# A change to a kernel

A Trainium2 kernel in Tile. Each change is traced through the code before it is run; then its result is given, and at the end why.

## The inputs

From the reference program:

~~~python
D_MODEL = 2048
BATCH = 1
SEQ = 256
DEPTH = 1
CHUNK = 64
HG_HEADS = 8
HG_DK = 128
HG_DV = 128
HG_WIDTH = HG_HEADS * HG_DV
AT_HEADS = 16
AT_DH = 64
AT_WIDTH = AT_HEADS * AT_DH
LEFT_CHUNKS = 8
BAND = (LEFT_CHUNKS + 1) * CHUNK
REL_CLIP = 256
N_REL = 2 * REL_CLIP + 1
D_FF = 4 * D_MODEL
N_BRANCH = 2
EPS = 1e-6
D_IN = 4 * HG_WIDTH + 3 * AT_WIDTH + N_BRANCH * D_MODEL
SPLIT_POINTS = (HG_WIDTH, 2 * HG_WIDTH, 3 * HG_WIDTH, 4 * HG_WIDTH,
                4 * HG_WIDTH + AT_WIDTH, 4 * HG_WIDTH + 2 * AT_WIDTH, 4 * HG_WIDTH + 3 * AT_WIDTH)
kernel_name = "hybrid_hgrn2_chunkattn_gated_block"
_drawn_inputs = setup_inputs
def setup_inputs(seed: int = 0) -> dict:
    key = jax.random.key(seed)
    ks = jax.random.split(key, 13)
    f32 = jnp.float32
    x = jax.random.normal(ks[0], (BATCH, SEQ, D_MODEL), f32)
    w_in = jax.random.normal(ks[1], (DEPTH, D_MODEL, D_IN), f32) * D_MODEL ** -0.5
    lb_logits = jax.random.normal(ks[2], (DEPTH + 1, HG_WIDTH), f32)
    hg_norm_w = 1.0 + 0.02 * jax.random.normal(ks[3], (DEPTH, HG_DV), f32)
    rel_bias = 0.1 * jax.random.normal(ks[4], (DEPTH, AT_HEADS, N_REL), f32)
    w_branch_a = jax.random.normal(ks[5], (DEPTH, HG_WIDTH, D_MODEL), f32) * HG_WIDTH ** -0.5
    w_branch_b = jax.random.normal(ks[6], (DEPTH, AT_WIDTH, D_MODEL), f32) * AT_WIDTH ** -0.5
    w_out = jax.random.normal(ks[7], (DEPTH, D_MODEL, D_MODEL), f32) * D_MODEL ** -0.5
    norm_mix_w = 1.0 + 0.02 * jax.random.normal(ks[8], (DEPTH, D_MODEL), f32)
    norm_mlp_w = 1.0 + 0.02 * jax.random.normal(ks[9], (DEPTH, D_MODEL), f32)
    w_up = jax.random.normal(ks[10], (DEPTH, D_MODEL, D_FF), f32) * D_MODEL ** -0.5
    w_down = jax.random.normal(ks[11], (DEPTH, D_FF, D_MODEL), f32) * D_FF ** -0.5
    norm_final_w = 1.0 + 0.02 * jax.random.normal(ks[12], (D_MODEL,), f32)
    return {"x": x, "w_in": w_in, "lb_logits": lb_logits, "hg_norm_w": hg_norm_w,
            "rel_bias": rel_bias, "w_branch_a": w_branch_a, "w_branch_b": w_branch_b,
            "w_out": w_out, "norm_mix_w": norm_mix_w, "norm_mlp_w": norm_mlp_w,
            "w_up": w_up, "w_down": w_down, "norm_final_w": norm_final_w}
def setup_inputs(seed=0):
    import zlib
    import numpy as np
    out = dict(_drawn_inputs(seed))
    spreads = {}
    factors = {'hg_norm_w': 21.624,
     'rel_bias': 44.645,
     'norm_mix_w': 5.431,
     'norm_mlp_w': 14.59,
     'norm_final_w': 24.835}
    for name, (base, spread) in spreads.items():
        noise = np.random.default_rng([zlib.crc32(name.encode()), seed]).standard_normal(out[name].shape)
        drawn = base * np.exp(spread * noise) if base else spread * noise
        out[name] = __import__('jax').numpy.asarray(drawn.astype(out[name].dtype))
    for name, factor in factors.items():
        out[name] = (out[name] * factor).astype(out[name].dtype)
    return out
~~~

## The kernel

This version passes the check below. Parts that the changes do not touch are left out, as marked.

~~~python
from contextlib import ExitStack
import concourse.bass as bass
import concourse.tile as tile
from concourse import mybir
from concourse._compat import with_exitstack
from concourse.masks import make_identity
F32 = mybir.dt.float32
F32R = mybir.dt.float32r
I32 = mybir.dt.int32
AF = mybir.ActivationFunctionType
ALU = mybir.AluOpType
AX = mybir.AxisListType
PSUM = bass.MemoryType.PSUM
P = 128
T = 256
NM = T // P
D = 2048
KD = D // P
FF = 8192
NC = 512
CH = 64
EPS = 1e-6
HG = 1024
DK = 128
NH = 4
NEG = -1e30
LN_MIN = 2.0 ** -64
C_HQ, C_HF, C_AQ, C_AK, C_GA, C_GB = 0, HG, 2 * HG, 3 * HG, 4 * HG, 4 * HG + D
C_HI, C_HG, C_AV = 0, HG, 2 * HG
def bc(ap, pos, n):
    dims = [list(d) for d in ap.ap]
    dims.insert(pos, [0, n])
    return bass.AP(tensor=ap.tensor, offset=ap.offset, ap=dims)
def rev(ap):
    (p, n), (step, size) = ap.ap
    return bass.AP(tensor=ap.tensor, offset=ap.offset + (size - 1) * step, ap=[[p, n], [-step, size]])
# ... lines 37 to 42 left out
):
# ... lines 44 to 46 left out
    const = ctx.enter_context(tc.tile_pool(name="const", bufs=1))
    apool = ctx.enter_context(tc.tile_pool(name="apool", bufs=8))
    small = ctx.enter_context(tc.tile_pool(name="small", bufs=4))
    wpool = ctx.enter_context(tc.tile_pool(name="wpool", bufs=1))
    ps_cms = [tc.tile_pool(name=n, bufs=2, space=PSUM) for n in ("ps_acc", "ps_tp", "ps_sm")]
    ps_acc, ps_tp, ps_sm = [cm.__enter__() for cm in ps_cms]
    vt = const.tile([P, 48], F32, name="vt")
    nc.scalar.dma_start(vt, cols)
    wmix, wmlp = vt[:, 0:16], vt[:, 16:32]
    ident = const.tile([P, P], F32, name="ident")
    make_identity(nc, ident)
    ones = const.tile([P, 1], F32, name="ones")
    nc.gpsimd.memset(ones, 1.0)
    warm = const.tile([P, P], F32, name="warm")
    ps_warm = ps_sm.tile([P, P], F32, name="ps_warm", tag="sm")
    with tc.high_priority(offset=10000):
        nc.vector.memset(warm, 0.0)
        for _ in range(12):
            nc.tensor.matmul(ps_warm, warm, warm, start=True, stop=True)
    mhalf = const.tile([P, 32], F32, name="mhalf")
    nc.gpsimd.memset(mhalf[:, 0:4], -0.5)
    room = small.tile([P, 88], F32, name="room", tag="room", bufs=1)
    nc.gpsimd.memset(room, 0.0)
    casts, marks = [], []
    def split(hi, lo, src, copy=None):
        casts[:] = [(copy or nc.scalar.copy)(hi, src)]
        return nc.vector.tensor_tensor(lo, src, hi.bitcast(F32), op=ALU.subtract)
    def rsqrt(dst, ssq, n, width, ms=None):
        if ms is None:
            ms = small.tile([P, width], F32, name="ms", tag=f"ms{width}")
        nc.vector.tensor_scalar(ms, ssq, 1.0 / n, EPS, op0=ALU.mult, op1=ALU.add)
        nc.gpsimd.tensor_tensor(dst, ms, mhalf[:, :width], op=ALU.pow)
    def new_act(what):
        return apool.tile([P, 4, 2, T], F32R, name=f"act_{what}", tag="act")
    def transpose4(src, what):
        tp = turns_in.tile([P, 4, P], F32, name=f"tp_{what}", tag="tp")
        for j in range(4):
            nc.tensor.transpose(tp[:, j, :], src[:, j * P:(j + 1) * P], ident)
        return tp
    def weights(w, n0, nkt, ncols, what, pieces=None, kt0=0, beside=0):
        kpr = 4 * NC // ncols
        half = kpr // 2
        pieces = list(pieces or ())
        for k0 in range(0, nkt, half):
            raw, wh, wl = (wpool.tile([P, 2 * NC], d, name=f"{t}_{what}_{k0}", tag=t, bufs=n).rearrange("p (a n) -> p a n", n=ncols)
                           for t, d, n in (("raw", F32, 6), ("wh", F32R, 4), ("wl", F32R, 4)))
            k8 = (kt0 + k0) % kpr
            a = 0
            while a < half:
                n = pieces.pop(0) if pieces else half
                (nc.scalar if k0 + a < beside else nc.sync).dma_start(
                    raw[:, a:a + n, :], w[n0 // ncols, (kt0 + k0) // kpr, :, k8 + a:k8 + a + n, :])
                with tc.high_priority(offset=2000):
                    split(wh[:, a:a + n], wl[:, a:a + n], raw[:, a:a + n], nc.vector.tensor_copy if n == 1 and not beside else None)
                for j in range(a, a + n):
                    yield k0 + j, wh[:, j, :], wl[:, j, :]
                a += n
    def new_acc(what):
        return ps_acc.tile([P, 2, NC], F32, name=f"acc_{what}", tag="acc")
    def mm3(acc, hi, lo, wh, wl, first, last):
        nc.tensor.matmul(acc, hi, wh, start=first, stop=False, skip_group_check=True)
        nc.tensor.matmul(acc, hi, wl, start=False, stop=False, skip_group_check=True)
        nc.tensor.matmul(acc, lo, wh, start=False, stop=last, skip_group_check=True)
    def lhs_of(lhs, kt, m):
        return [lhs[kt // 4][:, kt % 4, u, m * P:(m + 1) * P] for u in range(2)]
    behind = []
    def tick(n):
        if behind:
            behind[0][0] -= n
            while behind and behind[0][0] <= 0:
                behind.pop(0)[1]()
    def later(*steps):
        behind.extend([n, f] for n, f in steps)
    def gemm(lhs, w, n0, nkt, what):
        acc = new_acc(what)
        for kt, wh, wl in weights(w, n0, nkt, NC, what):
            tick(2)
            for m in range(NM):
                mm3(acc[:, m, :], *lhs_of(lhs, kt, m), wh, wl, kt == 0, kt == nkt - 1)
        return acc
    def gemm_t(rhs, w, n0, nkt, what):
        acc = new_acc(what)
        for a in weights(w, n0, nkt, T, what):
            tick(1)
            mm_t(acc, rhs, nkt, *a)
        return acc
    def mm_t(acc, rhs, nkt, kt, wh, wl):
        r = rhs[kt // 4][:, kt % 4]
        last = kt == nkt - 1
        def high():
            for cb in range(2):
                nc.tensor.matmul(acc[:, cb, :], wh[:, cb * P:(cb + 1) * P], r.rearrange("p u t -> p (u t)"),
                                 start=kt == 0, stop=last)
        def low():
            for cb in range(2):
                nc.tensor.matmul(acc[:, cb, 0:T], wl[:, cb * P:(cb + 1) * P], r[:, 0, :], start=False, stop=False)
        for f in (low, high) if last else (high, low):
            f()
    def add_parts(dst, acc):
        with tc.high_priority(offset=2000):
            nc.scalar.copy(dst, acc[:, :, T:])
            nc.vector.tensor_tensor(dst, acc[:, :, 0:T], dst, op=ALU.add)
    hpool_cm = tc.tile_pool(name="hpool", bufs=1, reuse_waits="tile")
    hp = hpool_cm.__enter__()
    def h2(what, bufs=10):
        return hp.tile([P, 2, T], F32, name=what, tag="h2", bufs=bufs)
    xT = [new_act(f"x{c}") for c in range(4)]
    accs = [new_acc("hf0"), new_acc("hq0")]
    ws = [weights(w_in_t, C_HF, KD, T, "hf0", (1, 1) + (2,) * 7),
# ... lines 156 to 158 left out
    xsq = small.tile([P, NM], F32, name="xsq", tag="xsq", bufs=1)
    def squares(m):
        xr = apool.tile([P, D], F32, name=f"xr{m}", tag="act")
        nc.sync.dma_start(xr, x[m * P:(m + 1) * P, :])
        nc.scalar.activation(xr, xr, AF.Square, accum_out=xsq[:, m:m + 1])
    done = [0, 0]
    for kt, n in zip(starts, steps):
        c, a = kt // 4, kt % 4
        xw = h2(f"xw{kt}")[:, :n]
        nc.sync.dma_start(xw, x_t[:, kt:kt + n, :])
        with tc.high_priority(offset=2000):
            for j in range(n):
                g, hi = wmix[:, kt + j:kt + j + 1], xT[c][:, a + j, 0, :]
                if kt < 2:
                    nc.vector.tensor_scalar(hi, xw[:, j, :], g, None, op0=ALU.mult)
                else:
                    nc.scalar.activation(hi, xw[:, j, :], AF.Copy, scale=g)
                nc.vector.scalar_tensor_tensor(xT[c][:, a + j, 1, :], xw[:, j, :], g, hi.bitcast(F32),
                                               op0=ALU.mult, op1=ALU.subtract)
        for i in range(2):
            while done[i] < kt + n:
                mm_t(accs[i], xT, KD, *next(ws[i]))
                done[i] += 1
    def rows(factors, what):
        wide = hp.tile([P, NM, P], F32, name=f"wide_{what}", tag="wide", bufs=1)
        nc.vector.tensor_copy(wide, bc(factors, 2, P))
        tp = ps_tp.tile([P, NM, P], F32, name=f"tp_{what}", tag="tp")
        for m in range(NM):
            nc.tensor.transpose(tp[:, m, :], wide[:, m, :], ident)
        r = const.tile([P, T], F32, name=f"rows_{what}")
        nc.vector.tensor_copy(r, tp.rearrange("p m t -> p (m t)"))
        return r
    l0, l1 = vt[:, 32:40], vt[:, 40:48]
    lb = const.tile([P, 8], F32, name="lb")
    omlb = const.tile([P, 8], F32, name="omlb")
    lm = const.tile([P, 8], F32, name="lm")
    e01 = const.tile([P, 2, 8], F32, name="e01")
# ... lines 196 to 203 left out
    def band(v, pattern, top):
        nc.gpsimd.memset(v, 1.0)
        nc.gpsimd.affine_select(v, v, pattern=pattern, compare_op=ALU.is_ge,
                                fill=0.0, base=0, channel_multiplier=1)
        nc.gpsimd.affine_select(v, v, pattern=[[-k, n] for k, n in pattern], compare_op=ALU.is_ge,
                                fill=0.0, base=top - 1, channel_multiplier=-1)
    LEVELS = (2, 8, 32)
    FAR = [[(0, 0, 0, 32), (1, 0, 1, 32)], [(2, 0, 0, 32), (3, 0, 1, 32)], [(a, 1, a, 64) for a in range(3)],
           [(3, 1, 3, 64)] + [(a, 2, a, 0) for a in range(4)]]
    HOMES = [(0, 0, slice(0, 2), slice(0, 2), 32), (1, 0, slice(2, 4), slice(0, 2), 32), (2, 1, slice(0, 3), slice(0, 3), 64),
             (3, 1, slice(3, 4), slice(3, 4), 64), (3, 2, slice(0, 4), slice(0, 4), 0)]
    mask1 = hp.tile([P, 64], F32, name="mask1")
    band(mask1, [[-2, 64]], 1)
    masks = hp.tile([P, len(LEVELS) - 1, 192], F32, name="masks", tag="e", bufs=2)
# ... lines 218 to 221 left out
    QUARTERS = [slice(32 * j, 32 * j + 32) for j in range(4)]
    own = hp.tile([P, 32], F32, name="own")
    odds = hp.tile([P, 16], F32, name="odds")
    steps_in = hp.tile([P, len(LEVELS) - 1, 48], F32, name="steps_in")
# ... lines 226 to 229 left out
    sds = [hp.tile([P, 2, NM, P], F32, name=f"sd{i}", tag=f"sd{i}", bufs=1) for i in range(2)]
    for sd in sds:
        nc.gpsimd.memset(sd, 0.0)
    reset = hp.tile([P, 2 * T], F32, name="reset")
    nc.gpsimd.memset(reset, 1.0)
    nc.gpsimd.memset(reset.rearrange("p (c t) -> p c t", t=CH)[:, :, 0:1], 0.0)
    hgw = hp.tile([P, DK], F32, name="hgw")
    nc.gpsimd.dma_start(hgw, bass.AP(tensor=hg_norm_w.tensor, offset=hg_norm_w.offset, ap=[[0, P], [1, DK]]))
    c128 = const.tile([P, 2, 4], F32, name="c128")
# ... lines 239 to 245 left out
    rstd = const.tile([P, NM], F32, name="rstd")
    rsqrt(rstd, xsq, D, NM)
    rstd_t = rows(rstd, "rstd")
    rstd8_t = const.tile([P, T], F32, name="rstd8_t")
    nc.vector.tensor_scalar(rstd8_t, rstd_t, 0.125, None, op0=ALU.mult)
    f1, z1 = h2("f1"), h2("zq1")
    add_parts(f1, acc_f1)
    add_parts(z1, gemm_t(xT, w_in_t, C_HQ + T, KD, "hq1"))
    def z_t(col, what, dst, factor, acc=None):
        add_parts(dst, acc or gemm_t(xT, w_in_t, col, KD, what))
        nc.vector.tensor_tensor(dst, dst, bc(factor, 1, 2), op=ALU.mult)
        return dst
    def hf_pair(u, f):
        nc.vector.tensor_tensor(f, f, bc(rstd_t, 1, 2), op=ALU.mult)
# ... lines 260 to 273 left out
    def hq_pair(u, z, g):
        nc.vector.tensor_tensor(z, z, bc(rstd_t, 1, 2), op=ALU.mult)
        s = h2(f"sq{u}")
        nc.scalar.activation(s, z, AF.Sigmoid)
        q = hp.tile([P, 16, 48], F32, name=f"q{u}", tag="q", bufs=2)
        parts32 = lambda a: a.rearrange("p h (j t) -> p (h j) t", t=32)
        nc.vector.scalar_tensor_tensor(q[:, :, 0:32], parts32(z), DK ** -0.5, parts32(s), op0=ALU.mult, op1=ALU.mult)
        odd = lambda a: a.rearrange("p j (t u) -> p j t u", u=2)[:, :, :, 1]
        nc.vector.tensor_tensor(q[:, :, 32:48], odd(q[:, :, 0:32]), odd(parts32(g)), op=ALU.mult)
        return q
    def v_chunk(g):
        acc = gemm(xT, w_in_n, C_HI + g * NC, KD, f"hi{g}")
        vs = []
        for m in range(NM):
            v = hp.tile([P, NC], F32, name=f"v{g}{m}", tag="tok", bufs=7)
            nc.scalar.activation(v, acc[:, m, :], AF.Copy, scale=rstd[:, m:m + 1])
            vs.append(v)
        return vs
    def hg_chunk(g):
        acc = gemm(xT, w_in_n, C_HG + g * NC, KD, f"hg{g}")
        gws = []
        for m in range(NM):
            s = hp.tile([P, NC], F32, name=f"gw{g}{m}", tag="tok", bufs=7)
            nc.scalar.activation(s, acc[:, m, :], AF.Sigmoid, scale=rstd[:, m:m + 1])
            nc.vector.scalar_tensor_tensor(s, acc[:, m, :], rstd[:, m:m + 1], s, op0=ALU.mult, op1=ALU.mult)
            s3 = s.rearrange("p (h d) -> p h d", d=DK)
            nc.vector.tensor_tensor(s3, s3, bc(hgw, 1, NH), op=ALU.mult)
            gws.append(s)
        return gws
    def hgrn_scores(n, made):
# ... lines 304 to 306 left out
        so = hp.tile([P, 2, P], F32, name=f"so{n}", tag="so", bufs=2)
        near = hp.tile([P, 4, 32], F32, name=f"near{n}", tag="near", bufs=2)
        held = {}
        def quarters(ps, keys, queries):
            for a in range(4):
                for j, r in enumerate(QUARTERS):
                    c = 4 * a + j
                    nc.tensor.matmul(ps[r, a, :], keys[:, 32 * c:32 * c + 32], queries[:, 48 * c:48 * c + 48], start=True, stop=True)
        def masked(i, B, ps):
            dst = near.rearrange("p a (n w) -> p a n w", w=4 * B)
            src = ps.rearrange("p a (n w) -> p a n w", w=6 * B)
            mask = steps_in[:, i, :].rearrange("p (n w) -> p n w", w=6 * B).bitcast(I32)
            for d0, k0, k1 in ((1, 0, 3), (2, 3, 5), (3, 5, 6)):
                k = slice(k0 * B, k1 * B)
                nc.vector.copy_predicated(dst[:, :, :, d0 * B:], bc(mask[:, :, k], 1, 4), src[:, :, :, k])
        def blocks():
            flat = lambda i: [t.rearrange("p n v b -> p (n v b)") for t in held[i][:2]]
            pa = ps_sm.tile([P, 2, 4, 48], F32, name=f"ps{n}_a", tag="sm")
            pb = ps_tp.tile([P, 4, 48], F32, name=f"ps{n}_b", tag="tp")
            pc = ps_sm.tile([P, 4, P], F32, name=f"ps{n}_c", tag="sm")
# ... lines 327 to 346 left out
        def factors(i, B):
# ... lines 348 to 351 left out
            el = hp.tile([P, npar, 4, B], F32, name=f"el{n}_{B}", tag="e", bufs=2)
            nc.vector.tensor_tensor(el, bc(end, 3, B), bv, op=ALU.subtract)
            nc.scalar.activation(el, el, AF.Exp)
            er = hp.tile([P, npar, 4, B], F32, name=f"er{n}_{B}", tag="e", bufs=2)
            rr = hp.tile([P, npar, 4], F32, name=f"rr{n}_{B}", tag=f"rr{B}", bufs=2)
# ... lines 357 to 367 left out
            kl = hp.tile([P, npar, 4, B], F32, name=f"kl{n}_{B}", tag="kl", bufs=3)
            nc.vector.tensor_tensor(kl, blocks(kk), el, op=ALU.mult)
            if B < 32:
                qr = hp.tile([P, npar, 6, B], F32, name=f"qr{n}_{B}", tag="qr", bufs=2)
# ... lines 372 to 375 left out
            else:
                qr = hp.tile([P, npar, 7, B], F32, name=f"qr{n}_{B}", tag="qr32", bufs=1)
# ... lines 378 to 383 left out
        def factors128():
# ... lines 385 to 388 left out
            d128 = small.tile([P, 2, 4], F32, name=f"d128{n}", tag="d128", bufs=2)
# ... lines 390 to 395 left out
            kc = hp.tile([P, 2, 4, 32], F32, name=f"kc{n}", tag="kc", bufs=1)
            nc.vector.tensor_tensor(kc, heads(kl)[:, :, 0], bc(c128, 3, 32), op=ALU.mult)
            ql = hp.tile([P, 2, 4, 32], F32, name=f"ql{n}", tag="ql", bufs=1)
# ... lines 399 to 401 left out
        def level128():
            kc, ql = held["128"]
            ps = ps_tp.tile([P, 2, P], F32, name=f"ps{n}_128", tag="tp")
            for h in range(2):
                nc.tensor.matmul(ps[:, h, :], kc[:, h].rearrange("p v b -> p (v b)"),
                                 ql[:, h].rearrange("p v b -> p (v b)"), start=True, stop=True)
            nc.scalar.copy(so, ps)
        f = [lambda i=i, B=B: factors(i, B) for i, B in enumerate(LEVELS)]
        def final():
            blocks()
            level128()
# ... lines 413 to 415 left out
    def hgrn_out(g, h0, sc, vs, gws):
        sd, so = sc
        n = f"{g}{h0}"
        hi, lo = ya[g][:, :, 0, :], ya[g][:, :, 1, :]
        os = []
        def outputs():
            po = ps_sm.tile([P, NM, 2, DK], F32, name=f"po{n}", tag="sm")
# ... lines 423 to 428 left out
            o = hp.tile([P, NM, 2, DK], F32, name=f"o{n}", tag="o", bufs=2)
            sq = hp.tile([P, NM, 2, DK], F32, name=f"osq{n}", tag="osq", bufs=1)
            s2 = small.tile([P, NM * 2], F32, name=f"os{n}", tag="os")
            nc.scalar.activation(sq, po, AF.Square)
            nc.vector.tensor_reduce(s2, sq.rearrange("p m h d -> p (m h) d"), axis=AX.X, op=ALU.add)
            ro = small.tile([P, NM * 2], F32, name=f"ro{n}", tag="ro")
# ... lines 435 to 441 left out
        def finish():
            tp = ps_tp.tile([P, 2, T], F32, name=f"tpo{n}", tag="tp")
            for m in range(NM):
                for h in range(2):
                    nc.tensor.transpose(tp[:, h, m * P:(m + 1) * P], os[0][:, m, h, :], ident)
            with tc.high_priority(offset=2000):
                split(hi[:, h0:h0 + 2, :], lo[:, h0:h0 + 2, :], tp)
        return outputs, finish
    def fq(u):
        if u == 0:
            f, z = f0, z0
        elif u == 1:
            f, z = f1, z1
        else:
            f, z = h2(f"f{u}"), h2(f"zq{u}")
            add_parts(f, gemm_t(xT, w_in_t, C_HF + u * T, KD, f"hf{u}"))
            add_parts(z, gemm_t(xT, w_in_t, C_HQ + u * T, KD, f"hq{u}"))
        made = {}
        def decay():
            made["g"], made["kk"], made["b"] = hf_pair(u, f)
        def query():
            made["q"] = hq_pair(u, z, made["g"])
        return made, decay, query
    def scores(n, made, gap, first=None, between=()):
        sc = []
        steps = []
        def one(i):
            if not i:
                out, fs = hgrn_scores(n, made)
                sc.extend(out)
                steps.extend(fs)
            steps[i]()
        todo = [(gap if i or first is None else first, lambda i=i: one(i)) for i in range(7)]
        for at, f in between:
            todo.insert(at, (gap, f))
        later(*todo)
        return sc
    def group(g, s0, s1, vs, gws, gap, gap2):
        parts = {}
        def outputs(h0, sc):
            parts[h0] = hgrn_out(g, h0, sc, vs, gws)
            parts[h0][0]()
        later(*[(gap, lambda h0=h0, sc=sc: outputs(h0, sc)) for h0, sc in ((0, s0), (2, s1))])
        return [(gap2, lambda h0=h0: parts[h0][1]()) for h0 in (0, 2)]
    ya += [new_act(f"ya{g}") for g in range(2)]
    a0, a1 = fq(0), fq(1)
    a0[1]()
    a0[2]()
    s0 = scores(0, a0[0], 5, 15, ((5, a1[1]), (8, a1[2])))
    vs0 = v_chunk(0)
    s1 = scores(1, a1[0], 4)
    gws0 = hg_chunk(0)
    turns0 = group(0, s0, s1, vs0, gws0, 6, 6)
    a2 = fq(2)
    later((3, a2[1]), (3, a2[2]), *turns0)
    s2 = scores(2, a2[0], 4)
    a3 = fq(3)
    later((3, a3[1]), (3, a3[2]))
    vs1 = v_chunk(1)
    s3 = scores(3, a3[0], 4)
    gws1 = hg_chunk(1)
    later(*group(1, s2, s3, vs1, gws1, 3, 6))
    acc_q = [gemm_t(xT, w_in_t, C_AQ + i * T, KD, f"aq0{i}") for i in range(2)]
    while behind:
        tick(9)
    hpool_cm.__exit__(None, None, None)
    tk = ctx.enter_context(tc.tile_pool(name="tokens", bufs=1, reuse_waits="tile"))
    xp = ctx.enter_context(tc.tile_pool(name="xpool", bufs=1, reuse_waits="tile"))
    bpool_cm = tc.tile_pool(name="bpool", bufs=1, reuse_waits="tile")
    bp = bpool_cm.__enter__()
    ps_cms.pop().__exit__(None, None, None)
    ps_cms.append(tc.tile_pool(name="ps_sc", bufs=1, space=PSUM, reuse_waits="tile"))
    ps_sc = ps_cms[-1].__enter__()
    yb = []
    TOK = 11
    def qk_chunk(col, what, factor, acc=None):
        return z_t(col, what, bp.tile([P, 2, T], F32, name=f"{what}T", tag="qk", bufs=6), factor, acc)
    def attn_pair(g, pr, qT, kT):
        sc = ps_sc.tile([P, 2, NC], F32, name=f"s{g}{pr}", tag="sc")
        with tc.high_priority(offset=2000):
            for d, q, k in ((slice(0, P), slice(0, P), slice(0, P)), (slice(P, 3 * P), slice(P, T), slice(0, T))):
                for j in range(2):
                    r = slice(64 * j, 64 * j + 64)
                    nc.tensor.matmul(sc[:, j, d], qT[r, q], kT[r, k], start=True, stop=True)
        return [attn_head(g * 8 + 2 * pr + j, sc[:, j, 0:3 * P]) for j in range(2)]
    def attn_head(hd, ps):
        bias = bp.tile([P, T], F32, name=f"bias{hd}", tag="bias", bufs=3)
        rb = rel_bias[hd]
        nc.gpsimd.dma_start(bias, bass.AP(tensor=rb.tensor, offset=rb.offset + P + 1, ap=[[1, P], [1, T]]))
        nc.gpsimd.memset(bias[0:CH, 0:CH], NEG)
        s = bp.tile([P, 3 * P], F32, name=f"sb{hd}", tag="s", bufs=2)
        nc.vector.tensor_tensor(s[:, 0:P], ps[:, 0:P], rev(bias[:, 0:P]), op=ALU.add)
        nc.vector.tensor_tensor(s[:, P:], ps[:, P:], rev(bias), op=ALU.add)
        mx = small.tile([P, 2], F32, name=f"mx{hd}", tag="mx")
        nc.vector.tensor_reduce(mx[:, 0:1], s[:, 0:P], axis=AX.X, op=ALU.max, negate=True)
        nc.vector.tensor_reduce(mx[:, 1:2], s[:, P:], axis=AX.X, op=ALU.max, negate=True)
        sums = small.tile([P, 2], F32, name=f"sum{hd}", tag="sums")
        nc.scalar.activation(s[:, 0:P], s[:, 0:P], AF.Exp, bias=mx[:, 0:1], accum_out=sums[:, 0:1])
        nc.scalar.activation(s[:, P:], s[:, P:], AF.Exp, bias=mx[:, 1:2], accum_out=sums[:, 1:2])
        rs = small.tile([P, 2], F32, name=f"rs{hd}", tag="rs")
        nc.vector.reciprocal(rs, sums)
        nc.vector.tensor_scalar(s[:, 0:P], s[:, 0:P], rs[:, 0:1], None, op0=ALU.mult)
        nc.vector.tensor_scalar(s[:, P:], s[:, P:], rs[:, 1:2], None, op0=ALU.mult)
        tp = ps_tp.tile([P, 3, P], F32, name=f"tpp{hd}", tag="tp")
        for i in (1, 2, 0):
            nc.tensor.transpose(tp[:, i, :], s[:, i * P:(i + 1) * P], ident)
        pt = bp.tile([P, 3, P], F32, name=f"pt{hd}", tag="pt", bufs=4)
        nc.scalar.copy(pt, tp)
        return pt
    def attn_values(g, p0, pairs, vs):
        hi, lo = yb[g][:, :, 0, :], yb[g][:, :, 1, :]
        po = ps_tp.tile([P, 2, T], F32, name=f"pa{g}{p0}", tag="tp")
        with tc.high_priority(offset=2000):
            for p, pts in ((1, pairs[1]), (0, pairs[0])):
                for i, src, dst in ((0, slice(0, 2), slice(0, T)), (1, slice(2, 3), slice(P, T))):
                    for j, pt in ((1, pts[1]), (0, pts[0])):
                        r, c = slice(64 * j, 64 * j + 64), P * (p0 + p) + 64 * j
                        nc.tensor.matmul(po[r, p, dst], vs[i][:, c:c + 64], pt[:, src, :].rearrange("p a t -> p (a t)"),
                                         start=i == 0, stop=i == 1, skip_group_check=True)
        split(hi[:, p0:p0 + 2, :], lo[:, p0:p0 + 2, :], po)
    def token(what, pool=None):
        if pool is not None:
            return pool.tile([P, NC], F32, name=what, tag="t2", bufs=8)
        return tk.tile([P, NC], F32, name=what, tag="t", bufs=TOK)
    def sigmoid(gate, acc, m):
        with tc.high_priority(offset=2000):
            nc.scalar.activation(gate, acc, AF.Sigmoid, scale=rstd[:, m:m + 1])
        return gate
    def fours(t):
        return t.rearrange("p (k t) -> p k t", t=P)
    def combos(lhs, what, home, made, blocks=None):
        a = {}
        def block(m, j):
            if blocks:
                a[m, j] = blocks[m, j]
                return
            a[m, j] = fours(token(f"a{m}{j}_{what}"))
            x = lhs[j][:, :, :, m * P:(m + 1) * P].bitcast(F32)
            nc.vector.tensor_tensor(a[m, j], x[:, :, 0, :], x[:, :, 1, :], op=ALU.add)
        def final(i, s):
            t = home.tile([P, 4, 2, P], F32R, name=f"S{i}_{what}", tag=f"S{i}", bufs=1)
            split(t[:, :, 0, :], t[:, :, 1, :], s)
            made[i] = [[t[:, k, u, :] for u in range(2)] for k in range(4)]
        def one():
            for m in range(NM):
                for j in range(2):
                    block(m, j)
            nc.vector.tensor_tensor(a[1, 1], a[1, 0], a[1, 1], op=ALU.subtract)
            final(5, a[1, 1])
        def two():
            nc.vector.tensor_tensor(a[1, 0], a[0, 0], a[1, 0], op=ALU.subtract)
            nc.vector.tensor_tensor(a[0, 0], a[1, 1], a[0, 0], op=ALU.subtract)
            nc.vector.tensor_tensor(a[0, 1], a[0, 1], a[0, 0], op=ALU.add)
            final(4, a[0, 1])
        return [one, two, lambda: final(2, a[0, 0]), lambda: final(7, a[1, 0])]
    homes = {}
    taken = {"wh": 0, "wl": 0}
    def buf(tag, what):
        if "fifth" in homes:
            taken[tag] += 1
        last = taken[tag] > 0 and taken[tag] % 5 == 0
        return (homes["fifth"] if last else wpool).tile([P, 2 * NC], F32R, name=f"{tag}_{what}", tag=tag, bufs=1 if last else 4)
    def piece(w, what, n0, k0, tag="raw"):
        pool, bufs = {"raw": (wpool, 6), "rawd": (xp, 2), "rawp": (xp, 3)}[tag]
        raw = pool.tile([P, 2 * NC], F32, name=f"{tag}_{what}", tag=tag, bufs=bufs)
        ncols = w.shape[-1]
        kpr = 4 * NC // ncols
        src = w[n0 // ncols:(n0 + NC) // ncols, k0 // kpr, :, k0 % kpr:k0 % kpr + 2, :].rearrange("c p a n -> p c a n")
        loads[:] = [nc.sync.dma_start(raw.rearrange("p (c a n) -> p c a n", a=2, n=ncols), src)]
        return raw, ncols < NC
    lows, loads = [], []
    def parts(raw, what):
        raw, turned = raw
        made = [buf(t, what) for t in ("wh", "wl")]
        dst, src = made, raw
        if turned:
            dst = [t.rearrange("p (a c n) -> p a c n", a=2, n=T) for t in made]
            src = raw.rearrange("p (c a n) -> p a c n", a=2, n=T)
        with tc.high_priority(offset=2000):
            lows.append(split(dst[0], dst[1], src))
        return [t.rearrange("p (a n) -> p a n", a=2) for t in made]
    pairs = {}
    def bank(what):
        if "banks" in homes:
            return homes["banks"].tile([P, NC], F32, name=f"acc_{what}", tag="k")
        row, col = what[-2:]
        if col not in pairs:
            pairs[col] = new_acc(what)
        return pairs[col][:, int(row) - 1, :]
    def evict(dst, acc):
        with tc.high_priority(offset=2000):
            nc.vector.tensor_tensor(dst, acc, dst, op=ALU.add)
    LATE = [(12, 13), (14, 15)]
    ITEMS = [(1, (8, 9)), (1, (10, 11)), (0, (8, 9)), (0, (10, 11)), (0, (12, 13)), (0, (14, 15))] + [(1, ks) for ks in LATE]
    class Unit:
        def __init__(self, lhs, S, w, n0, what, done, kt0=0, steps=lambda: (), start=5, fresh=False, held=False, tail=False):
            self.lhs, self.S, self.w, self.n0, self.what, self.done = lhs, S, w, n0, what, done
            self.kt0, self.make_steps, self.start, self.fresh, self.held, self.tail = kt0, steps, start, fresh, held, tail
            self.raw, self.dma, self.c, self.items, self.steps = {}, {}, {}, list(ITEMS), []
        def load(self, name):
            jj, n, tag = {"A": (0, 0, "raw"), "B": (0, 1, "raw"), "C": (1, 1, "raw"), "D": (1, 0, "rawd")}[name]
            self.raw[name] = [piece(self.w, f"{self.what}{name}{g}", self.n0 + n * NC, self.kt0 + 4 * jj + g, tag)
                              for g in (0, 2)]
        def load_item(self):
            n, ks = self.items.pop(0)
            self.raw[n, ks] = piece(self.w, f"{self.what}r{n}_{ks[0]}", self.n0 + n * NC, self.kt0 + ks[0],
                                    "raw" if self.tail and n and ks in LATE else "rawp")
            self.dma[n, ks] = loads[0]
        def bank(self, i):
            self.c[i] = bank(f"{self.what}c{i}")
            return self.c[i]
        def copy(self, dst, i):
            with tc.high_priority(offset=2000):
                nc.scalar.copy(dst, self.c[i])
            return dst
        def product(self, i, name, left, first=False):
            for g, raw in zip((0, 2), self.raw[name]):
                wh, wl = parts(raw, f"{self.what}p{i}{name}{g}")
                for a in range(2):
                    mm3(self.c[i], *left(g + a), wh[:, a], wl[:, a], first and not g + a, False)
        def block(self, m, jj):
            return lambda k: lhs_of(self.lhs(), k + 4 * jj, m)
        def comb(self, i):
            return lambda k: self.S()[i][k]
        def begun(self, i, j):
            self.bank(i)
            if self.fresh:
                x = self.lhs()[0]
                nc.tensor.matmul(self.c[i], x[:, 0, 0, 0:P], x[:, 0].rearrange("p u t -> p (u t)"), start=True, stop=False,
                                 skip_group_check=True)
            self.copy(self.c[i], j)
        def less(self, i, t):
            with tc.high_priority(offset=2000):
                nc.vector.tensor_tensor(self.c[i], self.c[i], t, op=ALU.subtract)
        def sums(self, dst, src):
            with tc.high_priority(offset=2000):
                for a, b in zip(self.raw[dst], self.raw[src]):
                    nc.vector.tensor_tensor(a[0], a[0], b[0], op=ALU.add)
        def sent(self, dst, src):
            with tc.high_priority(offset=2000):
                for a, b in zip(self.raw[dst], self.raw[src]):
                    nc.gpsimd.dma_start(a[0], b[0], accum_op=ALU.add)
        def plain(self, n, ks, which=range(NM)):
            while self.steps and self.steps[0][0] <= ks[-1] // 4:
                self.steps.pop(0)[1]()
            if (n, ks) not in self.raw:
                self.load_item()
            with ExitStack() as es:
                if marks and not n and ks in LATE:
                    es.enter_context(tc.issue_after(marks[0].ins))
                wh, wl = parts(self.raw[n, ks], f"{self.what}r{n}_{ks[0]}")
            def half(m, c=slice(0, NC)):
                for a, k in enumerate(ks):
                    mm3(self.c["12"[m] + "12"[n]][:, c], *lhs_of(self.lhs(), k, m), wh[:, a, c], wl[:, a, c], False, k == KD - 1)
            for m in which:
                half(m)
            return half
        def step(self, at):
            if self.steps and at >= (self.steps[0][2] if len(self.steps[0]) > 2 else self.start):
                self.steps.pop(0)[1]()
        def end(self, n):
            for m in range(NM):
                self.done(m, n, self.c["12"[m] + "12"[n]])
    late = []
    def flush():
        while late:
            late.pop(0)()
    def run(u, then=None):
        def q():
            if late:
                late.pop(0)()
        def item(x):
            if x and x.items:
                x.load_item()
        if not u.raw:
            u.load("A")
            u.load("B")
            u.load("C")
            u.load("D")
        for _ in range(3 - sum(type(k) is tuple for k in u.raw)):
            item(u)
        at = iter(range(99))
        u.bank("11")
        u.product("11", "A", u.block(0, 0), True)
        u.begun("21", "11")
        q()
# ... lines 728 to 730 left out
        u.bank("22")
        u.product("22", "A", u.comb(5), True)
        u.begun("12", "22")
        q()
        item(u)
        u.steps = list(u.make_steps())
        u.step(next(at))
        u.product("12", "C", u.comb(4))
        u.step(next(at))
        u.product("11", "D", u.block(0, 1))
        with ExitStack() as es:
            if u.fresh:
                es.enter_context(tc.issue_after(lows[-1].ins))
            u.sums("A", "C")
        u.sent("D", "A")
# ... lines 746 to 749 left out
        u.product("21", "A", u.comb(2))
        u1 = u.copy(token(f"u1_{u.what}"), "21")
        if then:
            with ExitStack() as es:
                if u.held:
                    es.enter_context(tc.issue_after(u.dma[0, (10, 11)].ins))
                then.load("A")
        u.step(next(at))
# ... lines 758 to 761 left out
        u.product("21", "B", u.comb(7))
        u2 = u.copy(token(f"u2_{u.what}"), "21")
        if then:
            then.load("B")
# ... lines 766 to 777 left out
        if u.tail:
            ends = [[u.plain(n, ks, ()) for ks in LATE] for n in range(2)]
            for m, n, c in ((0, 0, slice(0, NC)), (0, 1, slice(0, NC)), (1, 1, slice(0, T)), (1, 0, slice(0, NC)), (1, 1, slice(T, NC))):
                for h in ends[n]:
                    h(m, c)
# ... lines 783 to 791 left out
        u.end(0)
        while u.steps:
            u.step(99)
        def rest():
            u.plain(1, LATE[1])
            u.end(1)
        late.append(lambda: u.plain(1, LATE[0]))
        late.append(rest)
    Sx = {}
    for f in combos(xT, "x", tk, Sx):
        f()
    av = [[None] * NM for _ in range(2)]
    def values(m, n, acc):
        av[n][m] = token(f"av{n}{m}")
        nc.scalar.activation(av[n][m], acc, AF.Copy, scale=rstd[:, m:m + 1])
    def alone(u, then=None):
        run(u, then)
        flush()
        pairs.clear()
    qT = [qk_chunk(C_AQ + i * T, f"aq{i}", rstd8_t, acc_q[i]) for i in range(2)]
    kT = [qk_chunk(C_AK + i * T, f"ak{i}", rstd_t) for i in range(2)]
    for i in range(4):
        if i > 1:
            qT.append(qk_chunk(C_AQ + i * T, f"aq{i}", rstd8_t))
            kT.append(qk_chunk(C_AK + i * T, f"ak{i}", rstd_t))
        if not i:
            alone(Unit(lambda: xT, lambda: Sx, w_in_n, C_AV, "av", values))
        if not i % 2:
            yb.append(new_act(f"yb{i // 2}"))
        g, p0 = i // 2, i % 2 * 2
        both = [attn_pair(g, p0 + p, qT[i][:, p, :], kT[i][:, p, :]) for p in range(2)]
        attn_values(g, p0, both, av[g])
    ga, gb = [], []
    units = []
    for gates, c, col, what, fresh in ((ga, 0, C_GA, "ga", False), (ga, 2, C_GA, "ga", True), (gb, 0, C_GB, "gb", True), (gb, 2, C_GB, "gb", False)):
        def done(m, n, acc, gates=gates, c=c, what=what):
            while len(gates) <= c + n:
                gates.append([None] * NM)
            gates[c + n][m] = sigmoid(token(f"gate_{what}{c + n}{m}", tkb if (what == "ga") == (c == 2) else None), acc, m)
        units.append(Unit(lambda: xT, lambda: Sx, w_in_t, col + c * NC, f"{what}{c}", done, fresh=fresh, held=what == "ga" and c > 0))
    alone(*units[:2])
    del units[0]
    bpool_cm.__exit__(None, None, None)
    for cm in ps_cms[::-1]:
        cm.__exit__(None, None, None)
    homes["fifth"] = ctx.enter_context(tc.tile_pool(name="fifths", bufs=1, reuse_waits="tile"))
    tkb_cm = tc.tile_pool(name="gates", bufs=1, reuse_waits="tile")
    tkb = tkb_cm.__enter__()
    homes["banks"] = ctx.enter_context(tc.tile_pool(name="ps_k", bufs=6, space=PSUM, reuse_waits="tile"))
    ps_tp2 = ctx.enter_context(tc.tile_pool(name="ps_tp2", bufs=2, space=PSUM, reuse_waits="tile"))
    turns_in = ps_tp2
    def gemm2(lhs, w, n0, nkt, what):
        acc = [bank(f"{what}{m}") for m in range(NM)]
        for k in range(0, nkt, 2):
            wh, wl = parts(piece(w, f"{what}{k}", n0, k), f"{what}{k}")
            for m in range(NM):
                for a in range(2):
                    mm3(acc[m], *lhs_of(lhs, k + a, m), wh[:, a], wl[:, a], k + a == 0, k + a == nkt - 1)
        return acc
    for u, then in zip(units, units[1:] + [None]):
        run(u, then)
    flush()
    mT, Sm, m_sums = [], {}, []
    def turned(lhs, n, name, src):
        def one(m):
            if not m:
                lhs.append(new_act(name))
            hi, lo = lhs[n][:, :, 0, :], lhs[n][:, :, 1, :]
            split(hi[:, :, m * P:(m + 1) * P], lo[:, :, m * P:(m + 1) * P], transpose4(src[n][m], f"{name}{m}"))
        return [(n, lambda m=m: one(m)) for m in range(NM)]
    for n in range(4):
        for y, w, gate, what in ((ya, w_branch_a, ga[n], "ba"), (yb, w_branch_b, gb[n], "bb")):
            acc = gemm2(y, w, n * NC, 8, f"{what}{n}")
            for m in range(NM):
# ... lines 866 to 875 left out
        for m in range(NM):
            nc.vector.tensor_tensor(ga[n][m], ga[n][m], gb[n][m], op=ALU.add)
    m3 = ga[3]
    tkb_cm.__exit__(None, None, None)
    sp = ctx.enter_context(tc.tile_pool(name="spool", bufs=1, reuse_waits="tile"))
    dp = ctx.enter_context(tc.tile_pool(name="hstore", bufs=1, space=bass.MemoryType.DRAM))
    hd = [[dp.tile([P, NC], F32, name=f"hd{n}{m}", tag=f"hd{n}{m}") for m in range(NM)] for n in range(4)]
    h1 = [[None] * NM for _ in range(4)]
    ssq2 = small.tile([P, NM, 4], F32, name="ssq2", tag="ssq2")
# ... lines 885 to 887 left out
    def h_blocks(n0):
        def one(n, m):
            if not m:
                hT.append(new_act(f"h{n}"))
            hi, lo = hT[n][:, :, 0, :], hT[n][:, :, 1, :]
            t = h1[n][m]
            tp = transpose4(t, f"h{n}{m}")
            tmp = fours(token(f"hw_{n}_{m}"))
            hw[m, n] = tmp
            with tc.high_priority(offset=2000):
                nc.vector.tensor_tensor(tmp, tp, bc(wmlp[:, 4 * n:4 * n + 4], 2, P), op=ALU.mult)
                split(hi[:, :, m * P:(m + 1) * P], lo[:, :, m * P:(m + 1) * P], tmp)
            nc.scalar.activation(tp.rearrange("p k t -> p (k t)"), t, AF.Square, accum_out=ssq2[:, m, n:n + 1])
        def factor():
            ssum2 = small.tile([P, NM], F32, name="ssum2", tag="ssum")
            nc.vector.tensor_reduce(ssum2, ssq2, axis=AX.X, op=ALU.add)
            rsqrt(rstd2, ssum2, D, NM)
        def soon(f):
            with tc.high_priority(offset=2000):
                f()
            if 4 not in Sh:
                marks.append(casts[0])
        return [(n if n0 else 99, lambda n=n, m=m: one(n, m)) for n in (n0, n0 + 1) for m in range(NM)] + [
            (99, lambda f=f: soon(f), 6) for f in ([factor] if n0 else combos(hT, "h", sp, Sh, hw))]
    rstd2 = const.tile([P, NM], F32, name="rstd2")
    def h_out(m, n, acc):
        t = token(f"h1_{n}_{m}")
        with tc.high_priority(offset=2000):
            nc.gpsimd.dma_start(t, x[m * P:(m + 1) * P, n * NC:(n + 1) * NC])
        evict(t, acc)
        nc.gpsimd.dma_start(hd[n][m], t)
        h1[n][m] = t
    ssq3 = small.tile([P, NM, 6], F32, name="ssq3", tag="ssq3", bufs=1)
    ssum3 = small.tile([P, NM], F32, name="ssum3", tag="ssum")
    rstd3 = const.tile([P, NM], F32, name="rstd3")
    NQ = 4
# ... lines 924 to 926 left out
    for qd in range(NQ):
        last = qd == NQ - 1
        uT, rs, Su, blocks = [], {}, {}, {}
        def turns(c0, uT=uT, rs=rs, Su=Su, blocks=blocks, qd=qd):
            def one(c, m):
                if not m:
                    uT.append(new_act(f"u{qd}{c}"))
                hi, lo = uT[c][:, :, 0, :], uT[c][:, :, 1, :]
                tp = transpose4(rs[c, m], f"u{qd}{c}{m}")
                if c < 2:
                    blocks[m, c] = fours(token(f"a{m}{c}_u{qd}"))
                    nc.scalar.copy(blocks[m, c], tp)
                split(hi[:, :, m * P:(m + 1) * P], lo[:, :, m * P:(m + 1) * P], tp)
            return [(c, lambda c=c, m=m: one(c, m)) for c in (c0, c0 + 1) for m in range(NM)] + [
                (c0 + 1, f, 7) for f in ([] if c0 else combos(uT, f"u{qd}", tk, Su, blocks))]
        for c in range(0, 4, 2):
            def done(m, n, acc, c=c, rs=rs, qd=qd):
                t = token(f"r{qd}{c}{n}{m}")
                with tc.high_priority(offset=2000):
                    nc.scalar.activation(t, acc, AF.Relu, scale=rstd2[:, m:m + 1])
                nc.scalar.activation(t, t, AF.Square)
                rs[c + n, m] = t
            units.append(Unit(lambda: hT, lambda: Sh, w_up, qd * (FF // NQ) + c * NC, f"up{qd}{c}", done,
                              steps=(lambda turns=turns: turns(0)) if c else (lambda: ()) if qd else (lambda: h_blocks(2)), start=3 if c else 0, held=not qd and not c))
        def out_of(m, n, acc, c=slice(0, NC), last=last, qd=qd):
            if not last:
                t = token(f"y{qd}{n}{m}")
# ... lines 954 to 980 left out
        def finals():
            nc.gpsimd.memset(ssq3[:, :, 0:1], D * EPS)
            fin["w"] = apool.tile([P, D], F32, name="wf", tag="act")
            nc.gpsimd.dma_start(fin["w"], bass.AP(tensor=norm_final_w.tensor, offset=norm_final_w.offset, ap=[[0, P], [1, D]]))
            nc.scalar.activation(fin["w"], fin["w"], AF.Copy, scale=D ** 0.5)
            for m in range(NM):
                fin[m] = apool.tile([P, D], F32, name=f"fin{m}", tag="act")
                for n in range(4):
                    nc.gpsimd.dma_start(fin[m][:, n * NC:(n + 1) * NC], hd[n][m])
# ... lines 990 to 996 left out
_INS = ["x", "x_t", "cols", "w_in_t", "w_in_n", "hg_norm_w", "rel_bias", "w_branch_a", "w_branch_b", "w_out",
        "w_up", "w_down", "norm_final_w"]
_OUTS = [((1, 256, 2048), "float32")]
def kernel(**inputs):
# ... lines 1001 to 1010 left out
    def tiles(w, ncols):
        k, n = w.shape
        kpr = 4 * NC // ncols
        return w.reshape(k // (P * kpr), kpr, P, n // ncols, ncols).transpose(3, 0, 2, 1, 4)
    w = inputs["w_in"][0]
    inputs["w_in_t"] = tiles(_np.concatenate([w[:, 0:2 * HG], w[:, 4 * HG:6 * HG], w[:, 7 * HG:]], 1), T)
    inputs["w_in_n"] = tiles(_np.concatenate([w[:, 2 * HG:4 * HG], w[:, 6 * HG:7 * HG]], 1), NC)
    for name, ncols in (("w_branch_a", T), ("w_branch_b", T), ("w_out", NC), ("w_up", T), ("w_down", NC)):
        inputs[name] = tiles(inputs[name][0], ncols)
    for name in _INS:
        a = _np.ascontiguousarray(inputs[name])
        arrays[f"in_{name}_dram"] = a
        args.append(nc.dram_tensor(f"in_{name}_dram", a.shape, _mybir.dt.from_np(a.dtype), kind="ExternalInput").ap())
    for i, (shape, dtype) in enumerate(_OUTS):
        dt = _mybir.dt.from_np(_np.dtype(dtype))
        args.append(nc.dram_tensor(f"out_{i}_dram", shape, dt, kind="ExternalOutput").ap())
# ... lines 1027 to 1032 left out
~~~

## The check

Each version is built for the chip and then run in the instruction-level simulator with its race detector on. The run must end, and the outputs must be finite and agree with the reference within bounds. A version can fail by a data race, a semaphore race, a deadlock, NaN or inf, wrong values, a read of memory that it has not written, or a refusal by the build. The simulator fills memory that was never written with NaN and refuses most reads of bytes that still belong to an earlier tile. Tile gives a tile its slot at its first write; tiles of one tag take their slots in the order in which the code first writes them, while other ready work may be reordered; a deadlock over slots is found when the kernel is built.

## Change 1, to the kernel above

~~~diff
--- before.py
+++ after.py
@@ -509,29 +509,32 @@
     xp = ctx.enter_context(tc.tile_pool(name="xpool", bufs=1, reuse_waits="tile"))
     bpool_cm = tc.tile_pool(name="bpool", bufs=1, reuse_waits="tile")
     bp = bpool_cm.__enter__()
-    ps_cms.pop().__exit__(None, None, None)
-    ps_cms.append(tc.tile_pool(name="ps_sc", bufs=1, space=PSUM, reuse_waits="tile"))
-    ps_sc = ps_cms[-1].__enter__()
+    for _ in range(2):
+        ps_cms.pop().__exit__(None, None, None)
+    ps_cms += [tc.tile_pool(name=n, bufs=1, space=PSUM, reuse_waits="tile") for n in ("ps_sc", "ps_turn")]
+    ps_sc, ps_turn = [cm.__enter__() for cm in ps_cms[-2:]]
     yb = []
     TOK = 11
     def qk_chunk(col, what, factor, acc=None):
         return z_t(col, what, bp.tile([P, 2, T], F32, name=f"{what}T", tag="qk", bufs=6), factor, acc)
-    def attn_pair(g, pr, qT, kT):
-        sc = ps_sc.tile([P, 2, NC], F32, name=f"s{g}{pr}", tag="sc")
+    def attn_scores(g, p0, qT, kT):
+        sc = ps_sc.tile([P, 3, NC], F32, name=f"s{g}{p0}", tag="sc")
+        near = lambda p, j: sc[:, j, 2 * P + p * P:3 * P + p * P]
+        wide = lambda p, j: sc[:, 2, j * T:(j + 1) * T] if p else sc[:, j, 0:T]
         with tc.high_priority(offset=2000):
-            for d, q, k in ((slice(0, P), slice(0, P), slice(0, P)), (slice(P, 3 * P), slice(P, T), slice(0, T))):
-                for j in range(2):
-                    r = slice(64 * j, 64 * j + 64)
-                    nc.tensor.matmul(sc[:, j, d], qT[r, q], kT[r, k], start=True, stop=True)
-        return [attn_head(g * 8 + 2 * pr + j, sc[:, j, 0:3 * P]) for j in range(2)]
-    def attn_head(hd, ps):
+            for dst, p, j in ((wide, 1, 0), (wide, 0, 1), (wide, 0, 0), (near, 0, 1), (near, 1, 1), (wide, 1, 1), (near, 0, 0), (near, 1, 0)):
+                r = slice(64 * j, 64 * j + 64)
+                q, k = (slice(0, P),) * 2 if dst is near else (slice(P, T), slice(0, T))
+                nc.tensor.matmul(dst(p, j), qT[r, p, q], kT[r, p, k], start=True, stop=True)
+        return [[attn_head(g * 8 + 2 * (p0 + p) + j, near(p, j), wide(p, j)) for j in range(2)] for p in range(2)]
+    def attn_head(hd, near, wide):
         bias = bp.tile([P, T], F32, name=f"bias{hd}", tag="bias", bufs=3)
         rb = rel_bias[hd]
         nc.gpsimd.dma_start(bias, bass.AP(tensor=rb.tensor, offset=rb.offset + P + 1, ap=[[1, P], [1, T]]))
         nc.gpsimd.memset(bias[0:CH, 0:CH], NEG)
         s = bp.tile([P, 3 * P], F32, name=f"sb{hd}", tag="s", bufs=2)
-        nc.vector.tensor_tensor(s[:, 0:P], ps[:, 0:P], rev(bias[:, 0:P]), op=ALU.add)
-        nc.vector.tensor_tensor(s[:, P:], ps[:, P:], rev(bias), op=ALU.add)
+        nc.vector.tensor_tensor(s[:, 0:P], near, rev(bias[:, 0:P]), op=ALU.add)
+        nc.vector.tensor_tensor(s[:, P:], wide, rev(bias), op=ALU.add)
         mx = small.tile([P, 2], F32, name=f"mx{hd}", tag="mx")
         nc.vector.tensor_reduce(mx[:, 0:1], s[:, 0:P], axis=AX.X, op=ALU.max, negate=True)
         nc.vector.tensor_reduce(mx[:, 1:2], s[:, P:], axis=AX.X, op=ALU.max, negate=True)
@@ -542,7 +545,7 @@
         nc.vector.reciprocal(rs, sums)
         nc.vector.tensor_scalar(s[:, 0:P], s[:, 0:P], rs[:, 0:1], None, op0=ALU.mult)
         nc.vector.tensor_scalar(s[:, P:], s[:, P:], rs[:, 1:2], None, op0=ALU.mult)
-        tp = ps_tp.tile([P, 3, P], F32, name=f"tpp{hd}", tag="tp")
+        tp = ps_turn.tile([P, 3, P], F32, name=f"tpp{hd}", tag="tp")
         for i in (1, 2, 0):
             nc.tensor.transpose(tp[:, i, :], s[:, i * P:(i + 1) * P], ident)
         pt = bp.tile([P, 3, P], F32, name=f"pt{hd}", tag="pt", bufs=4)
@@ -550,7 +553,7 @@
         return pt
     def attn_values(g, p0, pairs, vs):
         hi, lo = yb[g][:, :, 0, :], yb[g][:, :, 1, :]
-        po = ps_tp.tile([P, 2, T], F32, name=f"pa{g}{p0}", tag="tp")
+        po = ps_turn.tile([P, 2, T], F32, name=f"pa{g}{p0}", tag="tp")
         with tc.high_priority(offset=2000):
             for p, pts in ((1, pairs[1]), (0, pairs[0])):
                 for i, src, dst in ((0, slice(0, 2), slice(0, T)), (1, slice(2, 3), slice(P, T))):
@@ -819,8 +822,7 @@
         if not i % 2:
             yb.append(new_act(f"yb{i // 2}"))
         g, p0 = i // 2, i % 2 * 2
-        both = [attn_pair(g, p0 + p, qT[i][:, p, :], kT[i][:, p, :]) for p in range(2)]
-        attn_values(g, p0, both, av[g])
+        attn_values(g, p0, attn_scores(g, p0, qT[i], kT[i]), av[g])
     ga, gb = [], []
     units = []
     for gates, c, col, what, fresh in ((ga, 0, C_GA, "ga", False), (ga, 2, C_GA, "ga", True), (gb, 0, C_GB, "gb", True), (gb, 2, C_GB, "gb", False)):
~~~

### Trace

1. Hunks in order.
 - Pools: two pops of `ps_cms` instead of one. `ps_sc` and the new `ps_turn` open, each `bufs=1`, in PSUM.
 - `attn_pair` becomes `attn_scores`: one tile `sc` `[P, 3, NC]` for four heads, with `near` and `wide` views and eight matmuls in a hand-written order.
 - `attn_head` takes `near, wide` in place of `ps`.
 - `tp` in `attn_head` and `po` in `attn_values` move from `ps_tp` (two slots) to `ps_turn` (one slot), tag "tp".
 - The call site passes whole `qT[i]` and `kT[i]`.

2. PSUM space and pool order. The list was opened as "ps_acc", "ps_tp", "ps_sm", so the two pops close `ps_sm`, then `ps_tp`, last opened first. `ps_acc` keeps 2 tiles of `[P, 2, NC]`, 4096 B each, which is 4 banks. `ps_sc` is 3*512*4 = 6144 B, 3 banks. `ps_turn` holds at most `[P, 2, T]` = 2048 B, 1 bank. The sum is 8 banks, exactly the 16 KiB that the Trainium skill's PSUM page gives per partition. The later `for cm in ps_cms[::-1]` closes `ps_turn`, `ps_sc`, `ps_acc`, and then `ps_k` (6) and `ps_tp2` (2) refill 8 banks.

3. Does anything use `ps_tp` after it closes? Printed users are `rows`, called for `rstd` earlier, and the hgrn closures `blocks`, `level128` and `finish`. All of those are queued through `later` or called earlier, and `while behind: tick(9)` empties the queue before the pops. `transpose4` takes `turns_in`, which is set to `ps_tp2` before `turned`, `h_blocks` and `turns` use it. The attention uses were both changed in the diff. No printed line touches the closed pool.

4. Does `ps_sc` overwrite old hgrn results? Banks of `ps_tp` and `ps_sm` pass to the new pools, so the first `sc` write must wait for the last readers of those old tiles, such as the `split` of `tpo`. Tile derives these waits from released tiles. No hand-made wait was removed with the pop.

5. Addresses in `sc`, by hand.
 - Bank 0: `wide(0,0)` columns 0–255, `near(0,0)` 256–383, `near(1,0)` 384–511.
 - Bank 1: `wide(0,1)` 0–255, `near(0,1)` 256–383, `near(1,1)` 384–511.
 - Bank 2: `wide(1,0)` 0–255, `wide(1,1)` 256–511.
 Eight regions are disjoint, each inside one bank, and together they fill 1536 columns. Every one is written once before the reads, so no NaN fill is read.

6. Operands. For `near`, `q, k = (slice(0, P),) * 2`; the conditional binds the whole tuple, and `dst is near` compares the same lambda object. `qT[r, p, 0:128]` is [64, 128], `kT[r, p, 0:128]` is [64, 128], output [128, 128]. For `wide`, `qT[r, p, 128:256]` by `kT[r, p, 0:256]` gives [128, 256]. These are the old pairs: `d` 0:P with q 0:P, k 0:P, and `d` P:3P with q P:T, k 0:T. Each Vector add has one PSUM input and one SBUF input, within the rule of one PSUM tensor input.

7. Accumulation bits. Each score matmul has `start=True, stop=True` and nothing later adds to its region. A start in bank 0 clears the bits of finished neighbours, and the Trainium skill's PSUM page says only the bits are cleared, not the data. The scores stand.

8. Row tiles. Operands with `r` = 0–63 (j=0) and 64–127 (j=1) sit on different row tiles with K=64. The PSUM page warns that two TensorE writes from different row tiles into one bank × quadrant collide, and queue order alone does not prevent it. Formerly `sc[:, j, d]` kept each j in its own bank. Now bank 2 takes both j. Can they overlap?
 The order is:
 1 `wide(1,0)` j0 bank 2; 2 `wide(0,1)` j1 bank 1; 3 `wide(0,0)` j0 bank 0; 4 `near(0,1)` j1 bank 1; 5 `near(1,1)` j1 bank 1; 6 `wide(1,1)` j1 bank 2; 7 `near(0,0)` j0 bank 0; 8 `near(1,0)` j0 bank 0.
 The bank-2 pair is numbers 1 and 6. Number 3 uses the same row tile as number 1, so it streams behind it. Number 6 is behind 2, 4 and 5 on its own row tile: 256+128+128 = 512 columns, against the 256 columns of number 1. The Trainium skill's TensorE page states that matmuls start and end in program order, so number 2 starts no earlier than number 1, and number 6 starts streaming at least 512 columns after it. An overlap would need number 1 to last twice its columns; even a drain of about 128 cycles leaves the margin. Numbers 1 and 2 use banks 2 and 1, 2 and 3 use banks 1 and 0, 3 and 4 use banks 0 and 1, 6 and 7 use banks 2 and 0: neighbours on different row tiles never share a bank.

9. Could the scheduler bring 1 and 6 together? All eight read the same two tiles, whose last writer is the `tensor_tensor` in `z_t` over the whole tile, so they become ready together and carry the same priority offset in code order. Other matmuls put among them only widen the gap. This step rests on code order holding among equally ready instructions, which leaves some residue.

10. Vector reads against PE writes. All eight writes come before every `attn_head` read in code. Tile orders a same-bank pair of two engines within a tensor, so the `near(0,0)` read follows numbers 3, 7 and 8. Bank 2 reads follow 1 and 6. No PE write of the same `sc` remains.

11. Deadlock over single slots. `sc` for i=1 waits for the eight adds of i=0. Those adds need `s` slots (2), freed once their transposes into `tp` run. `tp` of head h+1 waits for `nc.scalar.copy(pt, tp)` of head h. `pt` has 4 slots and a trip makes 4. `po` waits for head 3's copy, then reads all four `pt`; its `split` frees it for the next trip's first `tp`. Next trip's `pt` waits for those `po` matmuls, which depend on nothing later. `av` is filled by `alone(...)` before the first attention. The chain runs forward only, slower but without a cycle.

12. `po` and head indices. `po` in the single bank receives p=1 (i=0, then i=1) before p=0's start, per 64-partition half, so the p=1 sums are complete when p=0 clears the bits. Its matmuls use K=128, not differing row tiles. Head number `g*8 + 2*(p0+p) + j` equals the old `g*8 + 2*pr + j` with `pr = p0+p`; last trip i=3: 8+2*(2+1)+1 = 15. `pairs[p][j]` keeps its shape.

13. Weighing. Space, indices, masks and slot chains close. The riskiest new access is `wide(1,1)` into bank 2 after `wide(1,0)` from the other row tile; the order tuple, with three j=1 matmuls and one j=0 matmul between them, closes it. A bank conflict stays as the residual risk if a checker wants stronger ordering. The forecast is a pass.

Verdict before the run: it passes the check (chance of passing: 79 in 100).

### Result

The version failed with a data race.

~~~text
PsumBankConflict: PSUM bank conflict (core 0): PE WRITE(s00_3099) and the earlier PE WRITE(s00_3099) both use PSUM bank 6, partitions 0-31, and nothing orders them: the earlier instruction is PE instruction #1404 and engine PE is only synchronized with PE instructions through #1390. PSUM collision: two Tensor Engine matmuls from different row tiles (stationary operands at SBUF partitions 0 and 64, tiling mode 64x128) write the same PSUM bank quadrant (partitions 0-127 and 0-127) without ordering. The PE array runs different row tiles of one tiling mode concurrently; on trn2 this is NRT error 1004 (PSUM_COLLISION) at 4 or more fp32 columns per matmul and silently wrong sums at 1-2 columns.
Prior Instruction I-3100 :  PE Matmult wait:S[DVE_49]>=371 out=[dt.float32@s00_3099_set+1024:[[1536, 128], [1, 256]]] in=[dt.float32@ak0T_2586_set+256:[[512, 64], [1, 256]], dt.float32@aq0T_2578_set+384:[[512, 64], [1, 128]]] start_tensor_calc=True stop_tensor_calc=True tile_size=(64, 128) tile_position=(0, 0) 
Current Instruction I-3105 :  PE Matmult out=[dt.float32@s00_3099_set+1280:[[1536, 128], [1, 256]]] in=[dt.float32@ak0T_2586_set+33024:[[512, 64], [1, 256]], dt.float32@aq0T_2578_set+33152:[[512, 64], [1, 128]]] start_tensor_calc=True stop_tensor_calc=True tile_size=(64, 128) tile_position=(64, 0) 
~~~

## Trying a fix

Step 8 found the pair: I-3100 is number 1, `wide(1,0)`, offset 1024, row tile 0; I-3105 is number 6, `wide(1,1)`, offset 1280, row tile 64; both use bank 6. Column counts are no ordering. A repair needs a semaphore chain: a Vector read between them.

~~~diff
--- before.py
+++ after.py
@@ -522,10 +522,18 @@
         near = lambda p, j: sc[:, j, 2 * P + p * P:3 * P + p * P]
         wide = lambda p, j: sc[:, 2, j * T:(j + 1) * T] if p else sc[:, j, 0:T]
-        with tc.high_priority(offset=2000):
-            for dst, p, j in ((wide, 1, 0), (wide, 0, 1), (wide, 0, 0), (near, 0, 1), (near, 1, 1), (wide, 1, 1), (near, 0, 0), (near, 1, 0)):
-                r = slice(64 * j, 64 * j + 64)
-                q, k = (slice(0, P),) * 2 if dst is near else (slice(P, T), slice(0, T))
+        def score(dst, p, j):
+            r = slice(64 * j, 64 * j + 64)
+            q, k = (slice(0, P),) * 2 if dst is near else (slice(P, T), slice(0, T))
+            with tc.high_priority(offset=2000):
                 nc.tensor.matmul(dst(p, j), qT[r, p, q], kT[r, p, k], start=True, stop=True)
-        return [[attn_head(g * 8 + 2 * (p0 + p) + j, near(p, j), wide(p, j)) for j in range(2)] for p in range(2)]
+        for a in ((wide, 1, 0), (wide, 0, 1), (wide, 0, 0), (near, 0, 1), (near, 1, 1), (near, 0, 0), (near, 1, 0)):
+            score(*a)
+        made = []
+        for p in range(2):
+            for j in range(2):
+                if p and j:
+                    score(wide, 1, 1)
+                made.append(attn_head(g * 8 + 2 * (p0 + p) + j, near(p, j), wide(p, j)))
+        return [made[:2], made[2:]]
     def attn_head(hd, near, wide):
         bias = bp.tile([P, T], F32, name=f"bias{hd}", tag="bias", bufs=3)
~~~

`wide(1,1)` is now traced after head (1,0) has read bank 2. Tile orders same-bank accesses of two engines within a tensor, so this matmul waits for the Vector add, which waited for `wide(1,0)`. Banks 0 and 1 keep one row tile each, and the eight banks are unchanged. The new wait points forward through the `s` and `tp` slots, so no cycle is expected. The risk is the tracker missing disjoint columns, or a fault hidden so far. Chance of passing: 85 in 100.

The patched version passed the check.

The run bears out the cause: with a Vector read of bank 2 between the two writes, the conflict is gone; the patched version was not run on a chip. It cures the fault and keeps the shared tile. It gives up issuing all eight score matmuls before any add: `wide(1,1)` now also stands behind the heads traced before (1,0). The try says that a repair needs such a read, which is too strict: a bank of its own for each row tile is a repair too, though at 768 columns per row tile `sc` would then take four banks, one more than `ps_acc` and `ps_turn` leave.

## Why change 1 failed

The deciding rule, which step 8 cites and the message applies, is that different row tiles of one tiling mode may not write one bank and quadrant at the same time, and that something other than queue order must keep the two writes apart. Before the change, `sc[:, j, d]` gave each j a bank of its own. Whether the two writes would overlap on a chip is not run: in-order starts and ends make it doubtful, without settling it.

The trace in hindsight. Step 8 is where the forecast went wrong. It cited the rule that queue order is not enough, and then closed the pair with "512 columns, against the 256 columns of number 1". That is a timing estimate, assumed to count as ordering, and it was never asked whether any wait lies between the two. The failing version has none: both writes came before any Vector read of `sc`. The patched version puts such a read between them.

Step 9 added the premise that code order holds among ready instructions. The message agrees with it for this pair, naming I-3100 as the prior instruction, yet it does not help. Step 13 then treated four intervening matmuls as closure. The recounts in steps 2 and 5 hold, but disjoint columns do not matter here, since the conflict is by bank and quadrant.

To carry over. When a change packs matmul outputs of different row tiles (here operands at SBUF partitions 0 and 64) into one PSUM bank and quadrant, look for a synchronization between them. Intervening matmuls of the same tiling mode, however many columns they stream, are not accepted as one.
